# A change to a kernel

A Trainium2 kernel in raw Bass. Each change is traced through the code before it is run; then its result is given, and at the end why.

## The inputs

From the reference program:

~~~python
D_MODEL = 2048
BATCH = 1
SEQ = 256
DEPTH = 2
EPS = 1e-6
M_WIDTH = D_MODEL // 4
M_HEAD_DIM = 128
M_HEADS = M_WIDTH // M_HEAD_DIM
M_CHUNK = 128
M_CONV = 4
S_WIDTH = D_MODEL // 4
S_GROUP = 16
S_GROUPS = S_WIDTH // S_GROUP
S_STATE = 64
S_DT_MIN = 0.001
S_DT_MAX = 0.1
N_WIDTH = D_MODEL - M_WIDTH - S_WIDTH
N_HEAD_DIM = 128
N_HEADS = N_WIDTH // N_HEAD_DIM
N_KV_HEADS = N_HEADS // 4
CMP_BLOCK = 32
CMP_STRIDE = 16
CMP_HIDDEN = N_HEAD_DIM
SLC_BLOCK = 64
SLC_TOPK = 16
WINDOW = 512
Q_BLOCK = 128
ROPE_THETA = 10000.0
NEG_INF = -1e30
FORCED_SCORE = 1e9
D_FF = ((8 * D_MODEL // 3 + 127) // 128) * 128
FFN_CONV = 3
PROJ_SIZES = (2 * M_WIDTH, M_WIDTH, M_WIDTH, M_HEADS, M_HEADS, S_WIDTH, N_WIDTH, 6 * N_KV_HEADS * N_HEAD_DIM, 3 * N_HEADS)
D_PROJ = 4 * M_WIDTH + 2 * M_HEADS + S_WIDTH + N_WIDTH + 6 * N_KV_HEADS * N_HEAD_DIM + 3 * N_HEADS
kernel_name = "hybrid_mlstm_s5_nsa_trunk"
~~~

The reference program's inputs, by name, type and shape:

~~~text
x: float32 [1, 256, 2048]
c: float32 [1, 2048]
positions: int32 [1, 256]
w_ada: float32 [2, 2048, 12288]
b_ada: float32 [2, 12288]
g_pre_mix: float32 [2, 2048]
g_post_mix: float32 [2, 2048]
g_pre_ffn: float32 [2, 2048]
g_post_ffn: float32 [2, 2048]
w_in: float32 [2, 2048, 5152]
w_out: float32 [2, 2048, 2048]
m_conv_w: float32 [2, 4, 1024]
m_conv_b: float32 [2, 1024]
m_i_bias: float32 [2, 4]
m_f_bias: float32 [2, 4]
m_norm_g: float32 [2, 4, 128]
s_lam_re: float32 [2, 32, 64]
s_lam_im: float32 [2, 32, 64]
s_log_dt: float32 [2, 32]
s_b_re: float32 [2, 32, 64, 16]
s_b_im: float32 [2, 32, 64, 16]
s_c_re: float32 [2, 32, 16, 64]
s_c_im: float32 [2, 32, 16, 64]
s_d: float32 [2, 512]
s_w_glu: float32 [2, 512, 512]
s_b_glu: float32 [2, 512]
n_cmp_pos: float32 [2, 2, 32, 128]
n_cmp_w1: float32 [2, 2, 4096, 128]
n_cmp_w2: float32 [2, 2, 128, 128]
f_w_up: float32 [2, 2048, 11008]
f_conv_w: float32 [2, 3, 5504]
f_conv_b: float32 [2, 5504]
f_w_down: float32 [2, 5504, 2048]
~~~

## The kernel

This version passes the check below. Parts that the changes do not touch are left out, as marked.

~~~python
import numpy as np
import concourse.bass as bass
from concourse import mybir
from concourse.alu_op_type import AluOpType as ALU
from contextlib import ExitStack
F32 = mybir.dt.float32
F32R = mybir.dt.float32r
I32 = mybir.dt.int32
ACT = mybir.ActivationFunctionType
AX = mybir.AxisListType
P = 128
D, SEQ, DEPTH = 2048, 256, 2
EPS = 1e-6
KT = D // P
TT = SEQ // P
HD = 128
MH = 4
S_GROUPS, S_STATE, S_GROUP = 32, 64, 16
ST = S_GROUPS * S_STATE // P
UT = S_GROUPS * S_GROUP // P
SQ = ST // UT
SC = 2 * S_GROUP
NH, NKV = 8, 2
GQ = NH // NKV
CB, CS = 32, 16
NC = SEQ // CS - 1
DFF = ((8 * D // 3 + 127) // 128) * 128
FT = DFF // P
SCALE = float(HD) ** -0.5
NEG = -1e30
TWO_PI = 6.283185307179586
TURN = 1.0 / TWO_PI
MAGIC = 12582912.0
PI_1, PI_2 = 6.28125, 0.0019350051879882812
PI_3 = TWO_PI - PI_1 - PI_2
PI_IN = 3.1415925
TWO_PI_IN = 6.283185
CH = KT * P // 2
KH = KT // 2
RING = 5
SPLIT = 4
AHEAD = SPLIT
C_IN = 0
C_GATES = 80
C_CMP = 82
N_CMP = 8
C_OUT = C_CMP + N_CMP
C_UP = C_OUT + 2 * KT
C_DOWN = C_UP + 4 * FT
CHUNKS = C_DOWN + 2 * FT
NSPLIT = CHUNKS - N_CMP
BODY = 20
assert CHUNKS % RING == 0 and CHUNKS % SPLIT == 0 and BODY % RING == 0 and BODY % SPLIT == 0
CYCLES = CHUNKS // RING
G_I, G_F, G_N = 0, 32, 64
NXS = KT + FT
FREE = 5
T_O, T_U, T_Q, T_KV, T_QK, T_V = 0, 4, 8, 16, 28, 36
NPROJ = 40
T_KC, T_VC, T_KS, T_VS, T_KW, T_VW = (T_KV + 2 * j for j in range(6))
W_S5 = NPROJ
NMIX = 56
UC = 1024
UNITS = 6 * D // UC
UG = UC // P
UCH = KT
ASLOT = 4
A_OFF, _o = {}, 0
for _name, _w in (("g_pre_mix", KT), ("g_post_mix", KT), ("g_pre_ffn", KT), ("g_post_ffn", KT), ("m_conv_w", 32),
                  ("m_conv_b", 8), ("m_norm_g", 4), ("s_d", 4), ("s_b_glu", 4), ("lam_re", ST), ("lam_im", ST),
                  ("log_dt", ST), ("f_conv_w", 3 * FT), ("f_conv_b", FT), ("i_bias", 1), ("f_bias", 1),
                  ("cmp_pos", 2 * CB), ("s_b_re", UT * P), ("s_b_im", UT * P), ("s_c_re", ST * SC),
                  ("s_c_im", ST * SC), ("cmp_w2", 2 * P)):
    A_OFF[_name] = (_o, _w)
    _o += _w
A_W = _o
K_OFF, _o = {}, 0
for _name, _w in (("ident", P), ("ones", P), ("rot", P), ("mask", 2 * P), ("mask_t", P), ("cmp_mask", TT * NC),
                  ("cmp_valid", TT * NC), ("sel", MH * P), ("steps", SEQ), ("inv_freq", 1), ("half_pi", 1), ("eps", 1),
# ... lines 80 to 82 left out
K_W = _o
def trunk(nc, x, c_cols, pos, consts, aux_d, ada_d, ada_b, glu_d, stream, out):
    with ExitStack() as ctx:
        def sb(name, shape, dt=F32):
            return ctx.enter_context(nc.sbuf_tensor(name, shape, dt))
        xs = sb("xs", [P, TT, D])
        scratch = sb("scratch", [P, 2 * KT * SEQ])
        at = nc.sbuf_base - 2 * KT * SEQ * 4
        hT_hi = nc.alloc_sbuf_tensor_at("hT_hi", [P, KT, SEQ], F32R, offset=at, align_bytes=32)
        hT_lo = nc.alloc_sbuf_tensor_at("hT_lo", [P, KT, SEQ], F32R, offset=at + KT * SEQ * 4,
                                        align_bytes=32)
        mix = sb("mix", [P, NMIX, SEQ])
        ring = sb("ring", [P, RING, CH])
        w_hi = sb("w_hi", [P, SPLIT, CH], F32R)
        at_hi = nc.sbuf_base - SPLIT * CH * 4
# ... lines 98 to 100 left out
        x_lo = sb("x_lo", [P, 2, SEQ], F32R)
        ada_w = sb("ada_w", [P, ASLOT, UC])
        spare_hi = nc.alloc_sbuf_tensor_at("spare_hi", [P, SPLIT, CH], F32, offset=at_hi, align_bytes=32)
        spare_lo = nc.alloc_sbuf_tensor_at("spare_lo", [P, SPLIT, CH], F32, offset=at_lo, align_bytes=32)
        ada_acc = sb("ada_acc", [P, 2, UC])
        gt_row = scratch[:, 3 * D:4 * D]
        aux = sb("aux", [P, A_W])
# ... lines 108 to 113 left out
        gg = sb("gg", [P, KT])
        cs = sb("cs", [P, KT])
        craw = sb("craw", [P, KT])
        stat = sb("stat", [P, 8])
# ... lines 118 to 122 left out
        att_s = sb("att_s", [P, 2, 16])
        sg24 = sb("sg24", [3 * NH, SEQ])
        ps = ctx.enter_context(nc.psum_tensor("ps", [P, 8, 512], F32))
        def A(name, a=None, b=None, p=P):
            o, w = A_OFF[name]
            return aux[0:p, o + (a or 0):o + (w if b is None else b)]
        def K(name, a=None, b=None, p=P):
            o, w = K_OFF[name]
            return cst[0:p, o + (a or 0):o + (w if b is None else b)]
        ident, ones = K("ident"), K("ones")
        class Signal:
            def __init__(self, name, per_layer=None):
                self.sem = ctx.enter_context(nc.semaphore(name))
                self.per_layer = per_layer
                self.given = 0
            def by(self, ins, n=1):
                self.given += n
                ins.then_inc(self.sem, n)
                return ins
            def wait(self, eng, l, k):
                eng.wait_ge(self.sem, l * self.per_layer + k)
            def chain(self, eng, l, ins):
                self.by(ins)
                self.wait(eng, l, self.given)
        def sem(name):
            return ctx.enter_context(nc.semaphore(name))
        cst_in, x_in, c_in, pos_in = sem("cst_in"), sem("x_in"), sem("c_in"), sem("pos_in")
        aux_in = sem("aux_in")
        ring_full = [sem(f"ring_full{s}") for s in range(RING)]
        ada_full = [sem(f"ada_full{s}") for s in range(ASLOT)]
        glu_in = sem("glu_in")
        out_done = [sem(f"out_done{t}") for t in range(TT)]
        w_used = sem("w_used")
        hi_ready = sem("hi_ready")
        raw_free = sem("raw_free")
        xhi_ready, xlo_ready = sem("xhi_ready"), sem("xlo_ready")
        acc_zero, acc_bias = sem("acc_zero"), sem("acc_bias")
        ada_step = sem("ada_step")
        ada_red = sem("ada_red")
        mod_ready = sem("mod_ready")
        cs_ready, rope_dve, rope_act = sem("cs_ready"), sem("rope_dve"), sem("rope_act")
        rms_act = Signal("rms_act", 8)
        rstd = Signal("rstd", 8)
        dve = Signal("dve", DVE_STEPS)
        act = Signal("act", ACT_STEPS)
        x_ready = Signal("x_ready", 4)
        xn_ready = Signal("xn_ready", 4)
        h_tr = Signal("h_tr", 16)
        modA_ready = Signal("modA_ready", 2)
        h_hi = Signal("h_hi", 2 * KT)
        h_tmp = Signal("h_tmp", 2 * (8 - len(H_BY_ACT)))
        h_lo = Signal("h_lo", 16)
        gg_ready = Signal("gg_ready", 2)
        gt_mm = Signal("gt_mm", 2)
        gt_ready = Signal("gt_ready", 2)
        in_ev = sem("in_ev")
        gate_ev = Signal("gate_ev", 3)
        s5_pd, s5_pa = Signal("s5_pd", 5), Signal("s5_pa", 4)
        s5_ph = Signal("s5_ph", 2 * UT)
        s5_nf1, s5_nf = Signal("s5_nf1", 2 * UT), Signal("s5_nf", UT)
        s5_ai = Signal("s5_ai", 2 * UT)
        s5_tab = Signal("s5_tab", UT)
        s5_b = Signal("s5_b", ST // 2)
        s5_h = Signal("s5_h", ST // 2)
        s5_bv = Signal("s5_bv", ST // 2)
        s5_c = Signal("s5_c", ST // 2)
        s5_y = Signal("s5_y", UT)
        s5_g = Signal("s5_g", UT)
        glu_mm, glu_z, glu_y = Signal("glu_mm", 2), Signal("glu_z", 4), Signal("glu_y", 1)
        rp_mm, rp_ev, rp_t, rp_d = (Signal(n, 7) for n in ("rp_mm", "rp_ev", "rp_t", "rp_d"))
        vt_mm, vt_ev = Signal("vt_mm", 5), Signal("vt_ev", 5)
        blk_ready = Signal("blk_ready", 2)
        ch_g, cc_mm, cc_ev = Signal("ch_g", 2), Signal("cc_mm", 1), Signal("cc_ev", 2)
        ITEMS = [(g, qt, kind) for g in range(NKV) for qt in range(TT) for kind in range(3)]
        NI = len(ITEMS)
# ... lines 198 to 209 left out
        m_hsq = Signal("m_hsq", 2)
        ff_tap, ff_conv, ff_gelu, ff_mul = sem("ff_tap"), sem("ff_conv"), sem("ff_gelu"), sem("ff_mul")
        every = [v for v in list(locals().values()) if isinstance(v, Signal)]
        S5T = mix[:, W_S5:W_S5 + 16, :]
        s5_pt = S5T[:, 0:4, :]
        spare_t = scratch[:, D:2 * D].rearrange("p (a b) -> p a b", b=SEQ)
        s5_S = (S5T[:, 8:12, :], spare_t[:, 0:4, :])
        s5_C = (S5T[:, 12:16, :], spare_t[:, 4:8, :])
        def s5_phase(u):
            return s5_pt if u == 0 else spare_hi[:, u - 1, :].rearrange("p (a b) -> p a b", b=SEQ)
        def s5_hb(q, part):
            return spare_lo[:, q % 2, part * 2 * SEQ:(part + 1) * 2 * SEQ]
        SP5 = lambda i: s5p[:, i, :]
        xn = mix[:, 0:KT, :].rearrange("p a b -> p (a b)").rearrange("p (t d) -> p t d", t=TT)
        hflat = scratch[:, 0:2 * D]
        h_t = mix[:, KT:2 * KT, :]
        junk = h_t.rearrange("p a b -> p (a b)").rearrange("p (t d) -> p t d", t=TT)
        glu_w = spare_lo[:, 2:4, :].rearrange("p a b -> p (a b)")
        def mtile(t):
            return mix[:, t, :] if isinstance(t, int) else mix[:, bass.ds(t, 1), :].rearrange("p a b -> p (a b)")
        psf = ps[:, :, :].rearrange("p a b -> p (a b)")
        pr = hflat[:, 0:2048].rearrange("p (b h s) -> p b h s", b=2, h=GQ)
        pt = hflat[:, 2048:3072].rearrange("p (s n) -> p s n", s=2)
        vtok = S5T[:, 0:4, :].rearrange("p a b -> p (a b)").rearrange("p (a h s e) -> p a h s e", a=2, h=2, s=2)
        blk = scratch[:, 0:2 * CB * 2 * NC].rearrange(
            "p (v s h j) -> p v s h j", v=2, s=CB, h=2)
        hid = hflat[:, 3072:3072 + 60].rearrange("p (v n) -> p v n", v=2)
        kcT = hflat[:, 3136:3136 + 30]
        vct = hflat[0:NC, 3200:3200 + 256].rearrange("p (h e) -> p h e", h=2)
        def rp_buf(n):
            return spare_hi[:, 3, (n % 2) * 2 * SEQ:(n % 2 + 1) * 2 * SEQ].rearrange("p (a b) -> p a b", a=2)
        vm = S5T[:, 12:16, :].rearrange("p a b -> p (a b)").rearrange("p (c h e) -> p c h e", c=2, h=MH)
        def m_buf(i):
            return S5T[:, 2 * i:2 * i + 2, :].rearrange("p a b -> p (a b)")
        m_dt = [hflat[:, 512 * i:512 * i + 512] for i in range(2)]
        m_swb = [hflat[:, 1024 + 512 * i:1536 + 512 * i] for i in range(2)]
        m_kwb, m_C, m_n, m_qib = (hflat[:, 2048 + 512 * i:2560 + 512 * i] for i in range(4))
        def m_cv(i):
            return scratch[:, i * SEQ:(i + 1) * SEQ]
        m_tap = spare_hi[:, 0, :].rearrange("p (a b) -> p a b", b=SEQ)
        m_hb, m_tb = m_buf(0), m_buf(1)
        m_e1, m_e2 = m_buf(2), m_buf(3)
        block = ctx.enter_context(nc.Block())
        @block.sync
        def _(sp):
            sp.dma_start(cst[:, :], consts[:, :]).then_inc(cst_in, 16)
            sp.dma_start(xs[:, :, :], x.rearrange("b (t p) d -> p (b t) d", p=P)).then_inc(x_in, 16)
            sp.wait_ge(ada_step, 3 * UCH)
            for s in range(RING):
                sp.dma_start(ring[:, s, :], stream[s, :, :]).then_inc(ring_full[s], 16)
            with sp.Fori(1, DEPTH * CYCLES) as cyc:
                for s in range(RING):
                    at = sp.snap(cyc * RING + s)
                    sp.wait_ge(raw_free, cyc * RING + (s - RING + 1))
                    sp.dma_start(ring[:, s, :], stream[bass.ds(at, 1), :, :].rearrange("a p n -> p (a n)")
                                 ).then_inc(ring_full[s], 16)
            for t in range(TT):
                x_ready.wait(sp, DEPTH - 1, 3 + t)
                sp.dma_start(out[0, t * P:(t + 1) * P, :], xs[:, t, :]).then_inc(out_done[t], 16)
            for t in range(TT):
                sp.wait_ge(out_done[t], 16)
        @block.gpsimd
        def _(pool):
            def wait(sem_, value):
                value = value if isinstance(value, int) else pool.to_reg(value)
                pool.wait_ge(c_in, 16)
                pool.wait_ge(sem_, value)
            def unit(u, a, red):
                if not isinstance(u, int):
                    u = nc.s_assert_within(u, 0, DEPTH * UNITS - 1)
                if not isinstance(red, int) or red > 0:
                    wait(ada_red, red)
                pool.memset(ada_acc[:, a, :], 0.0).then_inc(acc_zero, 1)
                wait(acc_zero, u + 1)
                pool.dma_start(ada_acc[0:1, a, :], ada_b[bass.ds(u, 1), :]).then_inc(acc_bias, 16)
                for j in range(UCH):
                    s = j % ASLOT
                    if not isinstance(u, int) or UCH * u + j >= ASLOT:
                        wait(ada_step, UCH * u + (j - ASLOT + 1))
                    pool.dma_start(ada_w[:, s, :],
                                   ada_d[bass.ds(u * UCH + j, 1), :, :].rearrange("a p n -> p (a n)")).then_inc(ada_full[s], 16)
            pool.dma_start(craw[:, :], c_cols[:, :]).then_inc(c_in, 16)
            pool.dma_start(posi[:, :], pos[:, :]).then_inc(pos_in, 16)
            pool.dma_start(aux[:, :], aux_d[0, :, :]).then_inc(aux_in, 16)
            for u in range(4):
                unit(u, u % 2, u - 1)
            with pool.Fori(0, DEPTH) as l:
                with pool.Fori(0, 2) as i:
                    u = l * UNITS + i * 2
                    unit(u + 4, 0, u + 4)
                    unit(u + 5, 1, u + 4)
                def whole_turns(u):
                    for n, (b, first) in enumerate(((s5_S[u % 2], 1), (s5_C[u % 2], 2))):
                        wait(s5_ph.sem, l * s5_ph.per_layer + 2 * u + first)
                        s5_nf1.by(pool.tensor_scalar(b, b, -MAGIC, None, ALU.add, ALU.bypass))
                        wait(s5_nf1.sem, l * s5_nf1.per_layer + 2 * u + n + 1)
                        w = pool.tensor_tensor(b, b, s5_phase(u), ALU.subtract)
                    s5_nf.by(w)
                whole_turns(0)
                wait(w_used, l * CHUNKS + C_CMP)
                pool.dma_start(glu_w, glu_d[bass.ds(l, 1), :, :].rearrange("a p n -> p (a n)")).then_inc(glu_in, 16)
                rc = rope_c[:, :].unsqueeze(1).to_broadcast([P, 2, SEQ])
                rs = rope_s[:, :].unsqueeze(1).to_broadcast([P, 2, SEQ])
                def rope(n):
                    t = ROPE_TILES[n]
                    x2 = mix[:, t:t + 2, :]
                    wait(rp_ev.sem, l * 7 + n + 1)
                    pool.tensor_tensor(rp_buf(n), rp_buf(n), rs, ALU.mult)
                    rp_t.by(pool.tensor_tensor(x2, x2, rc, ALU.mult))
                    wait(rp_t.sem, l * 7 + n + 1)
                    rp_d.by(pool.tensor_tensor(x2, x2, rp_buf(n), ALU.add))
                def blocks(kv):
                    wait(rp_d.sem, l * 7 + 1)
                    for h in range(NKV):
                        x3 = mix[:, (T_KC, T_VC)[kv] + h, :].rearrange("p (n s) -> p s n", s=CS)
                        for hf in range(2):
                            o = A_OFF["cmp_pos"][0] + kv * CB + hf * CS
                            e = aux[:, o:o + CS].unsqueeze(2).to_broadcast([P, CS, NC])
                            b = pool.tensor_tensor(blk[:, kv, hf * CS:(hf + 1) * CS, h, :], x3[:, :, hf:hf + NC], e,
                                                   ALU.add)
                    blk_ready.by(b)
                rope(0)
# ... lines 332 to 339 left out
                for n in (4, 5, 6):
                    rope(n)
                wait(s5_h.sem, l * s5_h.per_layer + 6)
                cw, cb = A_OFF["m_conv_w"][0], A_OFF["m_conv_b"][0]
                keys = S5T[:, 8:12, :]
# ... lines 345 to 348 left out
                for j in (1, 2, 3):
                    wait(mc_p.sem, l * mc_p.per_layer + mc_p.given)
                    for i in range(4):
                        at_ = cw + 4 * (4 + i) + 3 - j
                        mc_p.by(pool.tensor_scalar(m_tap[:, i, j:SEQ], mix[:, T_QK + 4 + i, 0:SEQ - j],
                                                   aux[:, at_:at_ + 1], None, ALU.mult, ALU.bypass))
                    wait(mc_p.sem, l * mc_p.per_layer + mc_p.given)
                    mc_p.by(pool.tensor_tensor(keys[:, :, j:SEQ], keys[:, :, j:SEQ], m_tap[:, :, j:SEQ], ALU.add))
                for a in range(2):
                    unit(l * UNITS + (8 + a), a, l * UNITS + (7 + a))
                with pool.Fori(0, 2) as i:
                    unit(l * UNITS + 10 + i, 0, l * UNITS + 10 + i)
                with pool.If(l < DEPTH - 1):
                    with pool.Fori(2, 6) as i:
                        unit(l * UNITS + 10 + i, 0, l * UNITS + 10 + i)
                    nxt = nc.s_assert_within(l + 1, 1, DEPTH - 1)
                    wait(w_used, l * CHUNKS + C_DOWN + 1)
                    pool.dma_start(aux[:, :], aux_d[bass.ds(nxt, 1), :, :].rearrange("a p n -> p (a n)")
                                   ).then_inc(aux_in, 16)
        @block.tensor
        def _(pe):
            def full(c, cyc):
                pe.wait_ge(ring_full[c % RING], cyc * 16 + 16)
            def split_ready(n):
                pe.wait_ge(raw_free, n + 1)
            def reduce_unit(u, a, free, bank=7, col=0):
                if not isinstance(free, int) or free > 0:
                    pe.wait_ge(mod_ready, free)
                pe.wait_ge(ada_step, u * UCH + UCH)
                for k in range(UG):
                    m = pe.matmul(ps[:, bank, col + k:col + k + 1], ada_acc[:, a, k * P:(k + 1) * P], ones[:, 0:1], start=True, stop=True)
                m.then_inc(ada_red, 1)
            def norm_transposes(l, n):
                for t in range(TT):
                    xn_ready.wait(pe, l, 2 * n + t + 1)
                    for b in range(8):
                        for k in range(2):
                            m = pe.transpose(ps[:, b, k * SEQ + t * P:k * SEQ + (t + 1) * P],
                                             xn[:, t, (2 * b + k) * P:(2 * b + k + 1) * P], ident)
                        if t == TT - 1:
                            h_tr.by(m)
            def proj(n, c, bank, col=0, wait_ev=None, h_part=None):
                for half in range(2):
                    split_ready(n + half)
                    if wait_ev is not None and half == 0:
                        pe.wait_ge(*wait_ev)
                    if h_part is not None:
                        h_part(half)
                    s = (c + half) % SPLIT
                    for kk in range(KH):
                        k = half * KH + kk
                        ks = slice(kk * P, (kk + 1) * P)
                        for p, (w, h) in enumerate(((w_hi, hT_hi), (w_hi, hT_lo), (w_lo, hT_hi))):
                            m = pe.matmul(ps[:, bank, col:col + SEQ], w[:, s, ks], h[:, k, :],
                                          start=k == 0 and p == 0, stop=k == KT - 1 and p == 2)
                    m.then_inc(w_used, 1)
            def gate_rows(l, n):
                gg_ready.wait(pe, l, n + 1)
                for k in range(KT):
                    m = pe.matmul(ps[:, k // 4, (k % 4) * P:(k % 4 + 1) * P], gg[:, k:k + 1].to_broadcast([P, P]),
                                  ident, start=True, stop=True)
                gt_mm.by(m)
            def to_tokens(n, x0, c, k, last):
                xs_ = k % 2
                pe.wait_ge(xlo_ready, x0 + 1)
                for half in range(2):
                    split_ready(n + half)
                    s = (c + half) % SPLIT
                    for t in range(TT):
                        ts_ = slice(t * P, (t + 1) * P)
                        for p, (xx, w) in enumerate(((x_hi, w_hi), (x_hi, w_lo), (x_lo, w_hi))):
                            for b in range(2):
                                m = pe.matmul(ps[:, 4 * t + 2 * half + b, :], xx[:, xs_, ts_], w[:, s, b * 512:(b + 1) * 512],
                                              start=k == 0 and p == 0, stop=last and p == 2)
                    m.then_inc(w_used, 1)
            pe.wait_ge(cst_in, 16)
            for u in range(4):
                reduce_unit(u, u % 2, u)
            with pe.Fori(0, DEPTH) as l:
                norm_transposes(l, 0)
                with pe.Fori(0, 2) as i:
                    for s in range(BODY):
                        c = 2 * s
# ... lines 432 to 434 left out
                        if s in ADA_IN_PE:
                            a = ADA_IN_PE.index(s)
                            u = l * UNITS + i * 2 + (4 + a)
                            reduce_unit(u, a, u)
                proj(l * CHUNKS + C_GATES, C_GATES, 5)
# ... lines 440 to 443 left out
                def s5_in(q):
                    ut = q // 2
                    if q >= 1:
                        s5_bv.wait(pe, l, q)
                    for part, name in ((0, "s_b_re"), (1, "s_b_im")):
                        for half in range(2):
                            r = SC * (2 * (q % 2) + half)
                            o = A_OFF[name][0] + ut * P
                            m = pe.matmul(ps[:, 2 * part + half, 0:SEQ], aux[r:r + SC, o:o + P],
                                          mix[r:r + SC, T_U + ut, :], start=True, stop=True)
                    s5_b.by(m)
                def rotated(n):
                    if n >= 2:
                        rp_ev.wait(pe, l, n - 1)
                    t = ROPE_TILES[n]
                    rp_mm.by(pe.matmul(ps[:, 4 + n % 2, :], K("rot"), mix[:, t:t + 2, :], start=True, stop=True))
                def compress(i):
                    v, qr = i // 4, i % 4
                    if qr == 0:
                        blk_ready.wait(pe, l, v + 1)
                    c = C_CMP + i
                    full(c, l * CYCLES + c // RING)
                    for j in range(8):
                        pos_i = 8 * qr + j
                        m = pe.matmul(ps[:, 7, 64 * v:64 * v + 30], ring[:, c % RING, j * P:(j + 1) * P],
                                      blk[:, v, pos_i, :, :], start=pos_i == 0, stop=pos_i == CB - 1)
                    m.then_inc(w_used, 1)
# ... lines 471 to 474 left out
                for q in range(ST // 2):
# ... lines 476 to 480 left out
                    s5_h.wait(pe, l, q + 1)
                    if q % 2 == 0 and ut >= 1:
                        s5_y.wait(pe, l, ut)
                    for half in range(2):
# ... lines 485 to 621 left out
                for a in range(2):
                    reduce_unit(l * UNITS + (8 + a), a, l * UNITS + 8, 0, a * UG)
                pe.wait_ge(mod_ready, l * UNITS + 10)
                norm_transposes(l, 1)
                def up(i, k):
                    for col in range(2):
                        c = C_UP + 4 * k + 2 * col
                        proj(l * CHUNKS + i * BODY + c, c, k, col * SEQ,
                             (ff_mul, l * (FREE + FT) + i * 5 + (k + 1)) if col == 0 else None,
                             (lambda half: h_lo.wait(pe, l, 12 + 4 * half)) if k == col == 0 else None)
# ... lines 632 to 644 left out
                def down(i, k, peeled=False, last=False):
                    c = C_DOWN + 2 * k
                    to_tokens(l * CHUNKS + i * BODY + c, l * NXS + i * 10 + (KT + k), c, k if peeled else k + 2, last)
# ... lines 648 to 655 left out
        def _(s):
            s.wait_ge(c_in, 16)
            s.activation(cs[:, :], craw[:, :], ACT.Silu).then_inc(cs_ready, 1)
            for n, dst in enumerate((rope_s, rope_c)):
                s.wait_ge(rope_dve, ROPE_STEPS[n])
                s.activation(dst[:, :], mix[:, 2 + n, :], ACT.Sin).then_inc(rope_act, 1)
            s.wait_ge(x_in, 16)
            def apart(sem_, value):
                value = value if isinstance(value, int) else s.to_reg(value)
                s.wait_ge(c_in, 16)
                s.wait_ge(sem_, value)
            with s.Fori(0, DEPTH) as l:
                def w_head(c, i=0, used=True):
                    s.wait_ge(ring_full[c % RING], l * (CYCLES * 16) + i * (BODY // RING * 16) + (c // RING * 16 + 16))
                    if used:
                        s.wait_ge(w_used, l * CHUNKS + i * BODY + (c - SPLIT + 1))
                    s.activation(w_hi[:, c % SPLIT, :], ring[:, c % RING, :], ACT.Copy).then_inc(hi_ready, 1)
                def x_head(k, t, used=None):
                    src = mtile(t)
                    if used is not None:
                        apart(w_used, used)
                    s.activation(x_hi[:, k % 2, :], src, ACT.Copy).then_inc(xhi_ready, 1)
                def rms(n, src):
                    for t in range(TT):
                        if n == 2:
                            x_ready.wait(s, l, t + 1)
                        rms_act.by(s.activation(junk[:, t, :], src(t), ACT.Square, accum_out=stat[:, t:t + 1]))
                        rms_act.wait(s, l, 2 * n + t + 1)
                        rstd.by(s.activation(stat[:, 2 + t:3 + t], stat[:, t:t + 1], ACT.Sqrt, bias=K("eps"),
                                             scale=1.0 / D))
                def h_evac(n):
                    modA_ready.wait(s, l, n + 1)
                    for b in range(8):
                        h_tr.wait(s, l, 8 * n + b + 1)
                        for k in (2 * b, 2 * b + 1):
                            src = ps[:, b, k % 2 * SEQ:(k % 2 + 1) * SEQ]
                            if b in H_BY_ACT:
                                s.activation(h_t[:, k, :], src, ACT.Identity, bias=mod[:, 1, k:k + 1],
                                             scale=modA[:, k:k + 1])
                            h_hi.by(s.activation(hT_hi[:, k, :], src, ACT.Identity, bias=mod[:, 1, k:k + 1],
                                                 scale=modA[:, k:k + 1]))
                def gt_evac(n):
                    gt_mm.wait(s, l, n + 1)
                    gt_ready.by(s.activation(gt_row[:, :], psf[:, 0:D], ACT.Copy))
# ... lines 700 to 704 left out
                def in_tile(i, k, dst, head=True):
                    s.wait_ge(w_used, l * CHUNKS + i * (2 * BODY) + (2 * k + 2))
                    s.activation(dst, ps[:, k % 5, 0:SEQ], ACT.Copy).then_inc(in_ev, 1)
                    if head:
                        for c in (2 * k + AHEAD, 2 * k + AHEAD + 1):
                            w_head(c, i * 2)
                def phases(u):
                    ph, sn, co = s5_phase(u), s5_S[u % 2], s5_C[u % 2]
                    for j in range(SQ):
                        m = s.activation(ph[:, j, :], K("steps"), ACT.Copy, scale=s5p[:, 10, SQ * u + j:SQ * u + j + 1])
                    s5_ai.by(m)
                    s5_ai.wait(s, l, 2 * u + 1)
                    s5_ph.by(s.activation(sn, ph, ACT.Identity, bias=K("magic")))
                    s5_ai.by(s.activation(co, ph, ACT.Identity, bias=K("quarter")))
                    s5_ai.wait(s, l, 2 * u + 2)
                    s5_ph.by(s.activation(co, co, ACT.Identity, bias=K("magic")))
                for k in range(BODY):
                    in_tile(0, k, mix[:, k + T_U, :])
# ... lines 723 to 735 left out
                s.wait_ge(w_used, l * CHUNKS + C_CMP)
                gate_ev.by(s.activation(rows[:, 0, :], ps[G_I:G_I + MH, 5, 0:SEQ], ACT.Identity, bias=A("i_bias", p=4)))
                gate_ev.by(s.activation(rows[:, 1, :], ps[G_F:G_F + MH, 5, 0:SEQ], ACT.Identity, bias=A("f_bias", p=4)))
                gate_ev.by(s.activation(sg24[:, :], ps[G_N:G_N + 3 * NH, 5, 0:SEQ], ACT.Sigmoid))
                gt_evac(0)
                def tables(u):
                    s5_nf.wait(s, l, u + 1)
                    s.activation(s5_S[u % 2], s5_S[u % 2], ACT.Sin, scale=-TWO_PI_IN)
                    s5_tab.by(s.activation(s5_C[u % 2], s5_C[u % 2], ACT.Sin, scale=-TWO_PI_IN, bias=K("half_pi")))
                def rotated(n):
                    rp_mm.wait(s, l, n + 1)
                    if n >= 2:
                        rp_d.wait(s, l, n - 1)
                    rp_ev.by(s.activation(rp_buf(n), ps[:, 4 + n % 2, :].rearrange("p (a b) -> p a b", a=2), ACT.Copy))
# ... lines 750 to 754 left out
                act.chain(s, l, s.activation(rows[:, 2, :], rows[:, 2, :], ACT.Exp, scale=-1.0))
                mg_a.by(s.activation(rows[:, 2, :], rows[:, 2, :], ACT.Ln, bias=1.0))
                for u in range(UT):
                    if u + 1 < UT:
# ... lines 759 to 778 left out
                for n in range(4):
# ... lines 780 to 782 left out
                    glu_z.by(s.activation(S5T[:, 4 + n, :], ps[:, 4 + n // 2, (n % 2) * SEQ:(n % 2 + 1) * SEQ], ACT.Sigmoid,
                                          bias=aux[:, o + n:o + n + 1]))
                vt_mm.wait(s, l, 5)
                vt_ev.by(s.activation(gates_t[:, :, :], ps[:, 6, 0:64].rearrange("p (t n) -> p t n", t=2)[:, :, 0:24],
                                      ACT.Copy))
                mg_d.wait(s, l, 2)
                m_row.by(s.activation(rows[:, 0, :], rows[:, 5, :], ACT.Exp, scale=-1.0))
                m_row.by(s.activation(rows[:, 2, P:SEQ], rows[:, 4, P:SEQ], ACT.Exp, scale=-1.0, bias=rcol[:, 0:1]))
                mc_p.wait(s, l, 19)
                mc_a.by(s.activation(mix[:, T_QK + 4:T_QK + 8, :], S5T[:, 8:12, :], ACT.Silu))
# ... lines 793 to 801 left out
                def exps(n):
                    g, qt, kind = ITEMS[n]
                    nk = NC if kind == 0 else (qt + 1) * P
                    ns_m.wait(s, l, n + 1)
                    for h in range(GQ):
                        e = s.activation(pr[:, n % 2, h, 0:nk], pr[:, n % 2, h, 0:nk], ACT.Exp,
                                         bias=att_s[:, n % 2, h:h + 1], accum_out=att_s[:, n % 2, 4 + h:5 + h])
                    ns_e.by(e)
                exps(0)
# ... lines 811 to 826 left out
                for ck in range(2):
# ... lines 828 to 837 left out
                    m_ss.wait(s, l, ck + 1)
                    m_rs.by(s.activation(m_e2, ps[:, 2, :], ACT.Sqrt, bias=K("eps"), scale=1.0 / HD))
                m_out.wait(s, l, 2)
                glu_y.wait(s, l, 1)
# ... lines 842 to 850 left out
                rms(1, lambda t: psf[:, t * D:(t + 1) * D])
                rms(2, lambda t: xs[:, t, :])
                h_evac(1)
                wo, bo = A_OFF["f_conv_w"][0], A_OFF["f_conv_b"][0]
                def gelu(i, k):
                    t = mtile(i * 5 + k)
                    apart(ff_conv, (l * FT + i * 5 + k) * 2 + 2)
                    s.activation(t, t, ACT.Gelu_apprx_tanh).then_inc(ff_gelu, 1)
                def tap(i, k):
                    t = i * 5 + k
                    w = aux[:, bass.ds(t * 3 + (wo + 2), 1)]
                    b = aux[:, bass.ds(t + bo, 1)]
                    apart(w_used, l * CHUNKS + i * BODY + (C_UP + 4 * k + 4))
                    s.activation(mtile(t), ps[:, k, 0:SEQ], ACT.Identity, scale=w, bias=b).then_inc(ff_tap, 1)
                def up(i, k, first=False):
                    c = C_UP + 4 * k + AHEAD
                    w_head(c, i)
                    if not first:
                        gelu(i, k - 1)
                    for j in (1, 2, 3):
                        w_head(c + j, i)
                    tap(i, k)
                for k in range(5):
                    up(0, k, k == 0)
                with s.Fori(1, 8) as i:
                    for k in range(5):
                        up(i, k)
# ... lines 878 to 884 left out
                def down(i, k, head=True):
                    c = C_DOWN + 2 * k + AHEAD
                    if head:
                        w_head(c, i)
                        w_head(c + 1, i)
                        x_head(k, i * 10 + (k + 2), l * CHUNKS + i * BODY + (C_DOWN + 2 * k + 2))
                with s.Fori(0, 4) as i:
                    for k in range(10):
                        down(i, k)
                down(4, 0)
                s.wait_ge(w_used, (l + 1) * CHUNKS)
                rms(3, lambda t: psf[:, t * D:(t + 1) * D])
                x_ready.wait(s, l, 4)
        @block.vector
        def _(v):
            def tt(o, a, b, op):
                return v.tensor_tensor(o, a, b, op)
            def ts(o, a, s1, s2, op0, op1):
                return v.tensor_scalar(o, a, s1, s2, op0, op1)
            def stt(o, a, s, b, op0, op1):
                return v.scalar_tensor_tensor(o, a, s, b, op0, op1)
            def reduced_angle(step, src, k, r, shifted, scratch):
                step(ts(k, src, TURN, MAGIC, ALU.mult, ALU.add))
                step(ts(k, k, -MAGIC, None, ALU.add, ALU.bypass))
                step(stt(r, k, -PI_1, src, ALU.mult, ALU.add))
                step(stt(r, k, -PI_2, r, ALU.mult, ALU.add))
                step(stt(r, k, -PI_3, r, ALU.mult, ALU.add))
                step(ts(r, r, PI_IN, -PI_IN, ALU.min, ALU.max))
                step(ts(shifted, r, TWO_PI / 4, None, ALU.add, ALU.bypass))
                step(ts(scratch, shifted, PI_IN, -TWO_PI, ALU.is_gt, ALU.mult))
                step(tt(shifted, shifted, scratch, ALU.add))
                step(ts(shifted, shifted, PI_IN, -PI_IN, ALU.min, ALU.max))
            done = [0]
            def pro(ins):
                done[0] += 1
                ins.then_inc(rope_dve, 1)
                v.wait_ge(rope_dve, done[0])
            v.wait_ge(cst_in, 16)
            v.wait_ge(pos_in, 16)
            pro(v.tensor_copy(mix[:, 0, :], posi[:, :]))
            pro(ts(mix[:, 0, :], mix[:, 0, :], K("inv_freq"), None, ALU.mult, ALU.bypass))
            reduced_angle(pro, mix[:, 0, :], mix[:, 1, :], mix[:, 2, :], mix[:, 3, :], mix[:, 4, :])
            assert done[0] == ROPE_STEPS[1]
            v.wait_ge(cs_ready, 1)
            def ada_chunk(u, j, a=0):
                if j == 0:
                    v.wait_ge(acc_bias, u * 16 + 16)
                v.wait_ge(ada_full[j % ASLOT], u * (UCH // ASLOT * 16) + (16 * (j // ASLOT) + 16))
                if j:
                    v.wait_ge(ada_step, u * UCH + j)
                stt(ada_acc[:, a, :], ada_w[:, j % ASLOT, :], cs[:, j:j + 1], ada_acc[:, a, :], ALU.mult,
                    ALU.add).then_inc(ada_step, 1)
            def ada_finish(u, col):
                v.wait_ge(ada_red, u + 1)
                v.tensor_copy(col, ps[:, 7, 0:UG]).then_inc(mod_ready, 1)
            modf = mod[:, :, :].rearrange("p a b -> p (a b)")
            with v.Fori(0, 2) as i:
                for a in range(2):
                    for j in range(UCH):
                        ada_chunk(i * 2 + a, j, a)
                for a in range(2):
                    ada_finish(i * 2 + a, modf[:, bass.ds(i * (2 * UG) + (2 + a) * UG, UG)])
            v.wait_ge(x_in, 16)
            v.wait_ge(rope_act, 2)
            with v.Fori(0, DEPTH) as l:
                step = lambda ins: dve.chain(v, l, ins)
                def norm_in(n, gain):
                    v.wait_ge(mod_ready, l * UNITS + (4 if n == 0 else 10))
                    modA_ready.by(stt(modA[:, :], mod[:, 2, :], 1.0, A(gain), ALU.add, ALU.mult))
                    for t in range(TT):
                        rstd.wait(v, l, 4 * n + t + 1)
                        step(v.reciprocal(stat[:, 4 + t:5 + t], stat[:, 2 + t:3 + t]))
                        xn_ready.by(ts(xn[:, t, :], xs[:, t, :], stat[:, 4 + t:5 + t], None, ALU.mult, ALU.bypass))
                    modA_ready.wait(v, l, n + 1)
                    for b in range(8):
                        h_hi.wait(v, l, KT * n + 2 * b + 2)
                        if b not in H_BY_ACT:
                            for k in (2 * b, 2 * b + 1):
                                w = ts(h_t[:, k, :], ps[:, b, k % 2 * SEQ:(k % 2 + 1) * SEQ], modA[:, k:k + 1],
                                       mod[:, 1, k:k + 1], ALU.mult, ALU.add)
                            h_tmp.by(w)
                            h_tmp.wait(v, l, h_tmp.given)
                        h_lo.by(tt(hT_lo[:, 2 * b:2 * b + 2, :], h_t[:, 2 * b:2 * b + 2, :],
                                   hT_hi[:, 2 * b:2 * b + 2, :].bitcast(F32), ALU.subtract))
                def w_rest(c, i=0):
                    v.wait_ge(hi_ready, l * NSPLIT + i * BODY + (c + 1 - (N_CMP if c >= C_OUT else 0)))
                    tt(w_lo[:, c % SPLIT, :], ring[:, c % RING, :], w_hi[:, c % SPLIT, :].bitcast(F32),
                       ALU.subtract).then_inc(raw_free, 1)
                def x_rest(k, t, n):
                    v.wait_ge(xhi_ready, n + 1)
                    tt(x_lo[:, k % 2, :], mtile(t), x_hi[:, k % 2, :].bitcast(F32), ALU.subtract).then_inc(xlo_ready, 1)
                def residual(n):
                    gt_ready.wait(v, l, n + 1)
                    for t in range(TT):
                        rstd.wait(v, l, 4 * n + 2 + t + 1)
                        step(v.reciprocal(stat[:, 6 + t:7 + t], stat[:, 2 + t:3 + t]))
                        tmp = mix[:, 0:8, :].rearrange("p a b -> p (a b)")
                        step(stt(tmp, psf[:, t * D:(t + 1) * D], stat[:, 6 + t:7 + t], gt_row[:, :], ALU.mult, ALU.mult))
                        x_ready.by(tt(xs[:, t, :], xs[:, t, :], tmp, ALU.add))
                        x_ready.wait(v, l, 2 * n + t + 1)
                def gate_gain(n, gain):
                    gg_ready.by(tt(gg[:, :], mod[:, 0, :], A(gain), ALU.mult))
# ... lines 987 to 990 left out
                def s5_first():
                    s5_pa.wait(v, l, 1)
                    s5_pd.by(tt(SP5(1), A("lam_re"), SP5(0), ALU.mult))
                    step(tt(SP5(3), A("lam_im"), SP5(0), ALU.mult))
                    reduced_angle(step, SP5(3), SP5(4), SP5(5), SP5(6), SP5(9))
                    s5_pd.by(ts(SP5(10), SP5(5), TURN, None, ALU.mult, ALU.bypass))
                    s5_pd.by(tt(SP5(11), A("lam_re"), A("lam_re"), ALU.mult))
                    step(tt(SP5(12), A("lam_im"), A("lam_im"), ALU.mult))
                    step(tt(SP5(11), SP5(11), SP5(12), ALU.add))
                    dve.by(v.reciprocal(SP5(11), SP5(11)))
                def s5_second():
# ... lines 1002 to 1024 left out
                    s5_pd.by(tt(cr, b5[0], b5[1], ALU.subtract))
                    s5_pd.by(stt(ci, b5[2], -1.0, b5[3], ALU.mult, ALU.subtract))
                with v.Fori(0, 2) as i:
                    for k in range(BODY):
                        if k < BODY - 1:
                            for c in (2 * k + AHEAD, 2 * k + AHEAD + 1):
                                w_rest(c, i * 2)
                        else:
                            with v.If(i < 1):
                                for c in (2 * k + AHEAD, 2 * k + AHEAD + 1):
                                    w_rest(c, i * 2)
                        for j in range(2 * UCH * k // ADA_STEPS, 2 * UCH * (k + 1) // ADA_STEPS):
                            if j < 2 * UCH:
                                ada_chunk(l * UNITS + i * 2 + (4 + j // UCH), j % UCH, j // UCH)
                        if k in (3, 8):
                            with v.If(i < 1):
                                s5_first() if k == 3 else s5_second()
                        if k - 1 in ADA_IN_PE:
                            a = ADA_IN_PE.index(k - 1)
                            ada_finish(l * UNITS + i * 2 + (4 + a), modf[:, bass.ds((i * 2 + a) * UG, UG)])
                v.wait_ge(mod_ready, l * UNITS + 8)
                gate_gain(0, "g_post_mix")
                pv = S5T[:, 0:8, :].rearrange("p a b -> p (a b)").rearrange("p (i n) -> p i n", i=4)
                fl = lambda a: a.rearrange("p a b -> p (a b)")
                two = lambda a: a.rearrange("p (a b) -> p a b", a=2)
                def s5_out(u):
                    s5_c.wait(v, l, 2 * u + 2)
                    o = A_OFF["s_d"][0] + u
                    s5_y.by(stt(mix[:, T_U + u, :], mix[:, T_U + u, :], aux[:, o:o + 1], ps[:, 6, 0:SEQ],
                                ALU.mult, ALU.add))
                for q in range(ST // 2):
# ... lines 1056 to 1070 left out
                    step(tt(t1, t3, t2, ALU.subtract))
                    if hq == 0 and u:
                        s5_out(u - 1)
                    for half in range(2):
# ... lines 1075 to 1104 left out
                for ck in range(2):
                    cs_ = slice(ck * P, (ck + 1) * P)
                    step(v.tensor_tensor_scan(rows[:, 4, cs_], rows[:, 3, cs_], rows[:, 3, cs_],
                                              rcol[:, 0:1] if ck else 0.0, ALU.max, ALU.max))
                    step(tt(rows[:, 5, cs_], rows[:, 7, cs_], rows[:, 4, cs_], ALU.add))
                    if ck == 0:
# ... lines 1111 to 1113 left out
                for i in range(4):
# ... lines 1115 to 1118 left out
                    for j in (1, 2, 3):
                        (step if j < 3 else mc_d.by)(
                            stt(dst[:, j:SEQ], src[:, 0:SEQ - j], wj(3 - j), dst[:, j:SEQ], ALU.mult, ALU.add))
                glu_z.wait(v, l, 4)
                glu_y.by(tt(mix[:, T_U:T_U + 4, :], mix[:, T_U:T_U + 4, :], S5T[:, 4:8, :], ALU.mult))
                mc_a.wait(v, l, 2)
                def masked(n):
# ... lines 1126 to 1135 left out
                    else:
                        s3 = ps[:, b:b + 2, :].rearrange("p a (c s) -> p (a c) s", c=2)[:, :, 0:nk]
                        m3 = K("mask", (1 - qt) * P, 2 * P)
                    step(stt(p3, s3, SCALE, m3.unsqueeze(1).to_broadcast([P, GQ, nk]), ALU.mult, ALU.add))
                    ns_m.by(v.tensor_reduce(att_s[:, n % 2, 0:4], p3, AX.X, ALU.max, negate=True))
                def weighted(n):
                    g, qt, kind = ITEMS[n]
# ... lines 1143 to 1207 left out
                residual(0)
                v.wait_ge(ada_red, l * UNITS + 10)
                v.tensor_copy(modf[:, 4 * UG:6 * UG], ps[:, 0, 0:2 * UG]).then_inc(mod_ready, 2)
                norm_in(1, "g_pre_ffn")
                v.sem_inc(ff_mul, FREE)
                wo = A_OFF["f_conv_w"][0]
                def conv(i, k):
                    t = i * 5 + k
                    g = mtile(t)
                    w = aux[:, wo + 3 * t:wo + 3 * t + 3] if isinstance(t, int) else aux[:, bass.ds(t * 3 + wo, 3)]
                    a = ps[:, k, 0:SEQ]
                    v.wait_ge(ff_tap, l * FT + i * 5 + (k + 1))
                    for j in (1, 2):
                        if j == 2:
                            v.wait_ge(ff_conv, (l * FT + i * 5 + k) * 2 + 1)
                        stt(g[:, j:SEQ], a[:, 0:SEQ - j], w[:, 2 - j:3 - j], g[:, j:SEQ], ALU.mult,
                            ALU.add).then_inc(ff_conv, 1)
                def gated(i, k):
                    g = mtile(i * 5 + k)
                    v.wait_ge(ff_gelu, l * FT + i * 5 + (k + 1))
                    tt(g, g, ps[:, k % 5, SEQ:2 * SEQ], ALU.mult).then_inc(ff_mul, 1)
# ... lines 1229 to 1259 left out
                def down(i, k):
                    c = C_DOWN + 2 * k + AHEAD
                    w_rest(c, i)
                    w_rest(c + 1, i)
                    x_rest(k, i * 10 + (k + 2), l * NXS + i * 10 + (KT + k + 2))
# ... lines 1265 to 1271 left out
ROPE_TILES = [T_KC, T_KS, T_KW, T_Q, T_Q + 2, T_Q + 4, T_Q + 6]
ROPE_STEPS = (8, 12)
DVE_STEPS, ACT_STEPS = 165, 2
H_BY_ACT = (2, 5, 7)
ADA_STEPS, ADA_IN_PE = 18, (10, 18)
def _columns(a, n):
    return a.reshape(a.shape[0], n, P).transpose(0, 2, 1)
def _weights(i):
    out = np.empty((DEPTH, CHUNKS, P, CH), np.float32)
    def columns(w, c0, n):
        w = w[:, :, c0:c0 + n * P].reshape(DEPTH, 2, KH, P, n, P)
        return w.transpose(0, 4, 1, 3, 2, 5).reshape(DEPTH, 2 * n, P, CH)
    def rows(w, n):
        return w.reshape(DEPTH, n, P, 2, CH).transpose(0, 1, 3, 2, 4).reshape(DEPTH, 2 * n, P, CH)
    w_in = i["w_in"]
    at = 0
# ... lines 1288 to 1303 left out
    def put(name, a):
        o, w = A_OFF[name]
        out[:, :a.shape[1], o:o + w] = a.reshape(DEPTH, a.shape[1], w)
# ... lines 1307 to 1333 left out
    def put(name, a, rows=P):
        o, w = K_OFF[name]
        out[:rows, o:o + w] = np.asarray(a).reshape(rows, w)
# ... lines 1337 to 1357 left out
def kernel(**inputs):
# ... lines 1359 to 1375 left out
    args = [nc.dram_tensor(k, a.shape, mybir.dt.from_np(a.dtype), kind="ExternalInput").ap() for k, a in arrays.items()]
    args.append(nc.dram_tensor("out", (1, SEQ, D), F32, kind="ExternalOutput").ap())
# ... lines 1378 to 1381 left out
~~~

## The check

Each version is built for the chip and then run in the instruction-level simulator with its race detector on. The run must end, and the outputs must be finite and agree with the reference within bounds. A version can fail by a data race, a semaphore race, a deadlock, NaN or inf, wrong values, a read of memory that it has not written, or a refusal by the build. The simulator fills memory that was never written with NaN and refuses most reads of bytes that still belong to an earlier tile.

## Change 1, to the kernel above

~~~diff
--- before.py
+++ after.py
@@ -40,6 +40,7 @@
 RING = 5
 SPLIT = 4
 AHEAD = SPLIT
+HEAD_UNITS, HEAD_SLOTS = 4, 9
 C_IN = 0
 C_GATES = 80
 C_CMP = 82
@@ -156,6 +157,7 @@
         hi_ready = sem("hi_ready")
         raw_free = sem("raw_free")
         xhi_ready, xlo_ready = sem("xhi_ready"), sem("xlo_ready")
+        head_full = [sem(f"head_full{s}") for s in range(HEAD_SLOTS)]
         acc_zero, acc_bias = sem("acc_zero"), sem("acc_bias")
         ada_step = sem("ada_step")
         ada_red = sem("ada_red")
@@ -249,13 +251,21 @@
         m_tap = spare_hi[:, 0, :].rearrange("p (a b) -> p a b", b=SEQ)
         m_hb, m_tb = m_buf(0), m_buf(1)
         m_e1, m_e2 = m_buf(2), m_buf(3)
+        def head_slot(n):
+            n = n % HEAD_SLOTS
+            return ring[:, n, :] if n < RING else ada_w[:, n - RING, :]
         block = ctx.enter_context(nc.Block())
         @block.sync
         def _(sp):
             sp.dma_start(cst[:, :], consts[:, :]).then_inc(cst_in, 16)
-            sp.dma_start(xs[:, :, :], x.rearrange("b (t p) d -> p (b t) d", p=P)).then_inc(x_in, 16)
-            sp.wait_ge(ada_step, 3 * UCH)
+            for n in range(HEAD_UNITS * UCH):
+                if n >= HEAD_SLOTS:
+                    sp.wait_ge(ada_step, n - HEAD_SLOTS + 1)
+                sp.dma_start(head_slot(n), ada_d[n, :, :]).then_inc(head_full[n % HEAD_SLOTS], 16)
+                if n == 2 * HEAD_SLOTS:
+                    sp.dma_start(xs[:, :, :], x.rearrange("b (t p) d -> p (b t) d", p=P)).then_inc(x_in, 16)
             for s in range(RING):
+                sp.wait_ge(ada_step, max(n for n in range(HEAD_UNITS * UCH) if n % HEAD_SLOTS == s) + 1)
                 sp.dma_start(ring[:, s, :], stream[s, :, :]).then_inc(ring_full[s], 16)
             with sp.Fori(1, DEPTH * CYCLES) as cyc:
                 for s in range(RING):
@@ -274,7 +284,7 @@
                 value = value if isinstance(value, int) else pool.to_reg(value)
                 pool.wait_ge(c_in, 16)
                 pool.wait_ge(sem_, value)
-            def unit(u, a, red):
+            def bias(u, a, red):
                 if not isinstance(u, int):
                     u = nc.s_assert_within(u, 0, DEPTH * UNITS - 1)
                 if not isinstance(red, int) or red > 0:
@@ -282,6 +292,10 @@
                 pool.memset(ada_acc[:, a, :], 0.0).then_inc(acc_zero, 1)
                 wait(acc_zero, u + 1)
                 pool.dma_start(ada_acc[0:1, a, :], ada_b[bass.ds(u, 1), :]).then_inc(acc_bias, 16)
+            def unit(u, a, red):
+                bias(u, a, red)
+                if not isinstance(u, int):
+                    u = nc.s_assert_within(u, 0, DEPTH * UNITS - 1)
                 for j in range(UCH):
                     s = j % ASLOT
                     if not isinstance(u, int) or UCH * u + j >= ASLOT:
@@ -291,8 +305,10 @@
             pool.dma_start(craw[:, :], c_cols[:, :]).then_inc(c_in, 16)
             pool.dma_start(posi[:, :], pos[:, :]).then_inc(pos_in, 16)
             pool.dma_start(aux[:, :], aux_d[0, :, :]).then_inc(aux_in, 16)
-            for u in range(4):
-                unit(u, u % 2, u - 1)
+            for u in range(HEAD_UNITS):
+                if u:
+                    wait(acc_bias, u * 16)
+                bias(u, u % 2, u - 1)
             with pool.Fori(0, DEPTH) as l:
                 with pool.Fori(0, 2) as i:
                     u = l * UNITS + i * 2
@@ -929,7 +945,7 @@
             def ada_chunk(u, j, a=0):
                 if j == 0:
                     v.wait_ge(acc_bias, u * 16 + 16)
-                v.wait_ge(ada_full[j % ASLOT], u * (UCH // ASLOT * 16) + (16 * (j // ASLOT) + 16))
+                v.wait_ge(ada_full[j % ASLOT], (u - HEAD_UNITS) * (UCH // ASLOT * 16) + (16 * (j // ASLOT) + 16))
                 if j:
                     v.wait_ge(ada_step, u * UCH + j)
                 stt(ada_acc[:, a, :], ada_w[:, j % ASLOT, :], cs[:, j:j + 1], ada_acc[:, a, :], ALU.mult,
@@ -938,12 +954,22 @@
                 v.wait_ge(ada_red, u + 1)
                 v.tensor_copy(col, ps[:, 7, 0:UG]).then_inc(mod_ready, 1)
             modf = mod[:, :, :].rearrange("p a b -> p (a b)")
-            with v.Fori(0, 2) as i:
-                for a in range(2):
-                    for j in range(UCH):
-                        ada_chunk(i * 2 + a, j, a)
-                for a in range(2):
-                    ada_finish(i * 2 + a, modf[:, bass.ds(i * (2 * UG) + (2 + a) * UG, UG)])
+            def head_finish(u):
+                at = (2 + u) * UG
+                ada_finish(u, modf[:, at:at + UG])
+            for u in range(HEAD_UNITS):
+                for j in range(UCH):
+                    n = u * UCH + j
+                    if j == 0:
+                        v.wait_ge(acc_bias, u * 16 + 16)
+                    else:
+                        v.wait_ge(ada_step, n)
+                    v.wait_ge(head_full[n % HEAD_SLOTS], n // HEAD_SLOTS * 16 + 16)
+                    stt(ada_acc[:, u % 2, :], head_slot(n), cs[:, j:j + 1], ada_acc[:, u % 2, :], ALU.mult,
+                        ALU.add).then_inc(ada_step, 1)
+                    if u and j == UCH // 2:
+                        head_finish(u - 1)
+            head_finish(HEAD_UNITS - 1)
             v.wait_ge(x_in, 16)
             v.wait_ge(rope_act, 2)
             with v.Fori(0, DEPTH) as l:
~~~

### Trace

1. The diff, hunk by hunk.
- `HEAD_UNITS, HEAD_SLOTS = 4, 9` are added as module constants.
- `head_full` adds nine semaphores.
- `head_slot(n)` maps n % 9 to `ring` slots 0..4 or `ada_w` slots 0..3.
- SP now loads 64 modulation chunks into those nine slots, loads `xs` after chunk 18, and replaces the single `sp.wait_ge(ada_step, 3 * UCH)` with one wait per ring slot.
- Pool splits `unit` into `bias` and the chunk loads. For units 0..3 it runs only `bias`, with an added wait on `acc_bias`.
- `ada_chunk` bases its `ada_full` count on `u - HEAD_UNITS`.
- Vector replaces the `Fori` prologue with an unrolled loop that interleaves `head_finish`.

2. Shapes. CH = 16*128/2 = 1024 and UC = 1024, so `ring[:, n, :]` and `ada_w[:, n - RING, :]` are both [128, 1024] F32 views. The source `ada_d[n, :, :]` has the p and n axes that the old rearranged copy produced from one leading row, with the same flat index u * UCH + j. For n = 63 that is unit 3, j = 15. On Vector, `stt` takes the slot and `ada_acc`, both F32 in SBUF starting at partition 0, so the operand quadrants agree. The scalar `cs[:, j:j + 1]` also starts at partition 0. All operands are legal.

3. Could SP overwrite a slot still being read? For n = 9, SP waits for `ada_step` at 1, so chunk 0 has been consumed from slot 0. For n = 18 it waits for 10, and chunk 9 was the tenth increment. For n = 63 it waits for 55, and chunk 54 was the previous user of slot 0. The line `sp.wait_ge(ada_step, n - HEAD_SLOTS + 1)` is exact. Only Vector increments `ada_step`. The Trainium skill's TensorE page gives VectorE a strict FIFO queue, and the semaphore is attached to the `stt` itself.

4. Does Vector read a chunk before it lands? For n it waits for `head_full[n % 9]` at n // 9 * 16 + 16: n = 0 gives 16, n = 9 gives 32 on slot 0, n = 63 gives 128 on slot 0. Slot 0 receives chunks 0, 9, ..., 63, which is eight DMAs, or 128. The DMA page warns that two DMAs in flight on one semaphore can satisfy a wait early. Here the second DMA on a semaphore is issued only after Vector has consumed the first, and Vector had waited for that one's full 16. No two overlap.

5. Handover of `ring` to the weight stream. The max expression gives 63 for s = 0, then 55, 56, 57, 58 for s = 1..4; the waits are 64, 56, 57, 58, 59. Each covers the last `stt` that read the slot. `ring_full[s]` is untouched by the head loads, so its first count is still 16, and ACT's `w_head` waits for 16 at c = 0. The stream loop from cycle 1 keeps its `raw_free` waits. This handover is ordered.

6. Handover of `ada_w` to Pool. Slot 0 of `ada_w` is n % 9 = 5, last used by n = 59; slots 1, 2, 3 are last used by 60, 61, 62. Unit 4 waits for UCH * 4 + (j - 3): 61, 62, 63, 64 for j = 0..3. Needed are 60, 61, 62, 63. Each wait is one more than required, and since Vector had waited for `head_full`, the write after write is ordered as well.

7. `ada_full` counts. Pool no longer increments these for units 0..3, so unit 4 must start from zero. At l = 0, i = 0 the call passes u = 4: (4 - 4) * 64 + 16 = 16 for j = 0, and 64 for j = 12. A middle trip, u = 7, waits from 3 * 64 + 16 = 208; slot 0 has then had 12 loads before, or 192. For l = 1, u = 16: 12 units precede (4..11, then 12..15 inside the `If`), 768 + 16. The count matches. The remaining callers of `ada_chunk` are in omitted lines; they go through the same function with the same unit numbering, as far as the printed Pool order shows.

8. Does the `acc_bias` sequence hold without the chunk waits? Formerly, Pool's `ada_step` waits separated the bias DMAs. Now `wait(acc_bias, u * 16)` does: before bias 1 it requires 16, before bias 3 it requires 48. Unit 4 has no such wait, but `wait(ada_red, 4)` implies `ada_step` 64, which implies that Vector passed `acc_bias` at 64. Vector's waits 16, 32, 48, 64 therefore each have one meaning.

9. Is `ada_acc` reused too early? `bias(2, 0, 1)` waits for `ada_red` 1, after PE's reduction of unit 0; `bias(3, 1, 2)` waits for 2. For u = 0 and 1 red is -1 and 0, so no wait is needed for a fresh buffer. Memset precedes the bias row by `wait(acc_zero, u + 1)`. Vector's j = 0 waits for that unit's bias, and each later j waits for `ada_step` at n, covering the accumulator dependency on the same engine.

10. Deadlock in the new interleave? Unit 0 completes with `ada_step` 16. PE reduces unit 0, `ada_red` 1. Vector runs unit 1 up to j = 8, then `head_finish(0)` gets `ada_red` 1 and gives `mod_ready` 1. Unit 1 ends at 32; PE's reduction 1 needs `mod_ready` 1, held. Unit 2's bias needs only `ada_red` 1. At unit 2, j = 8, `head_finish(1)` needs `ada_red` 2, available. Unit 3's bias needs the same 2. `head_finish(2)` occurs at unit 3, j = 8; reduction 3 needs `mod_ready` 3; `head_finish(3)` closes with 4. SP blocks only on `ada_step`, whose next producers already have their chunks loaded. No cycle.

11. PSUM bank 7. PE writes it for unit u only after `mod_ready` u, attached to the Vector copy. Vector reads after `ada_red` u + 1. Matmul and copy do not overlap.

12. `modf` columns: (2 + u) * 8 gives 16, 24, 32, 40. The old form i * 16 + (2 + a) * 8 gives the same with u = 2i + a. `norm_in` waits for `mod_ready` 4.

13. `xs` moved later. ACT and Vector both wait for `x_in` before their layer loops; SP issues it after a wait for `ada_step` 10, which depends on `cs_ready` and the rope prologue, and the printed prologue on ACT reaches neither through `x_in`. ACT's `s.wait_ge(x_in, 16)` follows the Silu and both Sin calls. No circle.

14. Builder limits. Nine semaphores join a set that the printed declarations put short of the 256 on the core, of which some are reserved. The expression `u - HEAD_UNITS` subtracts an integer from a loop expression whose minimum is 4, giving 0 or more. No SBUF is added.

15. Weighing. The riskiest new access is the reuse of `ada_w` and `ring` across the prologue boundary; it is closed by `wait(ada_step, UCH * u + (j - ASLOT + 1))` and by the per-slot `sp.wait_ge(ada_step, max(...) + 1)`. No fault was found in counts, ordering or operands. The version is forecast to pass, with slight doubt left for omitted callers of `ada_chunk`.

Verdict before the run: it passes the check (chance of passing: 88 in 100).

### Result

The version passed the check. It also gave the right result on a Trainium2 chip.

## Why change 1 passed

A near version failed with a semaphore race:

~~~text
SemaphoreRace: DVE (I-8465) waits for semaphore $132 acc_bias >= 16, which can be met by Pool (I-256) (incremented it to 16) and also by Pool (I-260) (incremented it to 32): on hardware the wait may pass after either.
~~~

From that version to this one:

~~~diff
--- before.py
+++ after.py
@@ -307,4 +307,6 @@
             pool.dma_start(aux[:, :], aux_d[0, :, :]).then_inc(aux_in, 16)
             for u in range(HEAD_UNITS):
+                if u:
+                    wait(acc_bias, u * 16)
                 bias(u, u % 2, u - 1)
             with pool.Fori(0, DEPTH) as l:
~~~

The near version broke at `acc_bias`. Splitting `unit` left four `bias` calls with no chunk loads between them. Before that, unit 0's loads ended in `wait(ada_step, UCH * u + (j - ASLOT + 1))`, which is 12 at j = 15. Vector adds to `ada_step` only after it has passed `acc_bias` at 16, so the bias 1 DMA could not yet be in flight.

In the near version red is -1 and 0 for units 0 and 1, so no `ada_red` wait stands between the two bias DMAs. `wait(acc_zero, u + 1)` only holds each bias DMA behind its own unit's memset. The message says that Vector's wait for 16 can be met by I-256 (to 16) or I-260 (to 32); these are likely the bias 0 and bias 1 DMAs. The deciding rule is on the Trainium skill's DMA page: two DMAs in flight on one semaphore can fill each other's count.

`wait(acc_bias, u * 16)` demands 16, 32 and 48 before the bias DMAs of units 1, 2 and 3. It is also needed at units 2 and 3: `ada_red` 1 shows only that unit 0 is done, and `ada_red` 2 only units 0 and 1. Unit 4 needs no such line, because `ada_red` 4 implies that Vector passed 64. The near version on a chip: not run.

The trace in hindsight. The forecast was right. Step 8 decided it: it found that the removed `ada_step` waits had separated the bias DMAs and that `wait(acc_bias, u * 16)` replaces them. The near version's race confirms this.

Step 10 is false where it says "Unit 2's bias needs only `ada_red` 1" and that unit 3's "needs the same 2". They also wait for `acc_bias` 32 and 48 (and `acc_zero` 3 and 4 before the DMA). No cycle follows, since the earlier bias DMAs raise `acc_bias` by themselves.

Step 15 named the slot reuse as riskiest, while the near version broke at `acc_bias`.

Steps 7 and 15 left the omitted callers of `ada_chunk` open; the pass settles that for the simulator, and the separate chip run gave the right result.

To carry over. When chunk loads are moved off a queue, check which of their waits also kept two DMAs on one shared semaphore from being in flight together, and test each remaining wait (here `ada_red`) for every unit, the first two included.
